# A change to a kernel

A Trainium2 kernel in raw Bass for eight cores. Each change is traced through the code before it is run; then its result is given, and at the end why.

## The inputs

From the reference program:

~~~python
D_MODEL = 1024
BATCH = 8
SEQ = 2048
DEPTH = 2
DEC_BATCH = 128
DEC_SEQ = 1
A_WIDTH = D_MODEL * 3 // 8
A_DK = 64
A_DV = 64
A_HEADS = A_WIDTH // A_DK
B_WIDTH = D_MODEL * 3 // 8
B_DV = 64
B_HEADS = B_WIDTH // B_DV
B_DK = B_DV // 2
B_QK = B_HEADS * B_DK
GLA_RANK = 16
GLA_TAU = 16.0
C_WIDTH = D_MODEL - A_WIDTH - B_WIDTH
C_GROUP = 16
C_GROUPS = C_WIDTH // C_GROUP
C_STATE = 64
MIX_WIDTH = A_WIDTH + B_WIDTH + C_WIDTH
CHUNK = 64
NORM_EPS = 1e-6
IN_SIZES = (A_WIDTH, A_WIDTH, A_WIDTH, A_WIDTH, B_QK, B_QK, B_WIDTH, B_WIDTH, GLA_RANK, C_WIDTH, C_WIDTH)
IN_TOTAL = sum(IN_SIZES)
def setup_inputs(seed: int = 0) -> dict:
    key = jax.random.key(seed)
    ks = jax.random.split(key, 32)
    f32 = jnp.float32
    def nrm(k, shape, scale):
        return jax.random.normal(k, shape, f32) * scale
    log_dt = jax.random.uniform(ks[20], (DEPTH, C_GROUPS), f32,
                                minval=math.log(1e-3), maxval=math.log(1e-1))
    a_im = math.pi * jnp.arange(C_STATE, dtype=f32)
    return {
        'x_prompt': nrm(ks[0], (BATCH, SEQ, D_MODEL), 1.0),
        'x_sample': nrm(ks[1], (DEC_BATCH, DEC_SEQ, D_MODEL), 1.0),
        'state_hgrn': nrm(ks[2], (DEPTH, DEC_BATCH, A_HEADS, A_DK, A_DV), 0.5),
        'state_gla': nrm(ks[3], (DEPTH, DEC_BATCH, B_HEADS, B_DK, B_DV), 1.0),
        'state_s5_re': nrm(ks[4], (DEPTH, DEC_BATCH, C_GROUPS, C_STATE), 0.5),
        'state_s5_im': nrm(ks[5], (DEPTH, DEC_BATCH, C_GROUPS, C_STATE), 0.5),
        'norm_g': 1.0 + nrm(ks[6], (DEPTH, D_MODEL), 0.02),
        'w_in': nrm(ks[7], (DEPTH, D_MODEL, IN_TOTAL), D_MODEL ** -0.5),
        'hg_lb_logits': nrm(ks[8], (DEPTH, A_WIDTH), 0.5),
        'hg_norm_g': 1.0 + nrm(ks[9], (DEPTH, A_WIDTH), 0.02),
        'gla_w2': nrm(ks[10], (DEPTH, GLA_RANK, B_QK), GLA_RANK ** -0.5),
        'gla_b2': nrm(ks[11], (DEPTH, B_QK), 0.01),
        'gla_norm_g': 1.0 + nrm(ks[12], (DEPTH, B_WIDTH), 0.02),
        's5_A_re': -0.5 + nrm(ks[13], (DEPTH, C_GROUPS, C_STATE), 0.01),
        's5_A_im': a_im + nrm(ks[14], (DEPTH, C_GROUPS, C_STATE), 0.01),
        's5_B_re': nrm(ks[15], (DEPTH, C_GROUPS, C_STATE, C_GROUP), (2 * C_GROUP) ** -0.5),
        's5_B_im': nrm(ks[16], (DEPTH, C_GROUPS, C_STATE, C_GROUP), (2 * C_GROUP) ** -0.5),
        's5_C_re': nrm(ks[17], (DEPTH, C_GROUPS, C_GROUP, C_STATE), C_STATE ** -0.5),
        's5_C_im': nrm(ks[18], (DEPTH, C_GROUPS, C_GROUP, C_STATE), C_STATE ** -0.5),
        's5_D': nrm(ks[19], (DEPTH, C_WIDTH), 1.0),
        's5_log_dt': log_dt,
        's5_w_glu': nrm(ks[21], (DEPTH, C_WIDTH, C_WIDTH), C_WIDTH ** -0.5),
        's5_b_glu': nrm(ks[22], (DEPTH, C_WIDTH), 0.01),
        'w_out': nrm(ks[23], (DEPTH, MIX_WIDTH, D_MODEL), MIX_WIDTH ** -0.5),
        'final_norm_g': 1.0 + nrm(ks[24], (D_MODEL,), 0.02),
    }
~~~

## The kernel

This version passes the check below. Parts that the changes do not touch are left out, as marked.

~~~python
import math
import numpy as np
import ml_dtypes
from contextlib import ExitStack
import concourse.bass as bass
import concourse.mybir as mybir
from concourse.bass_utils import run_bass_kernel_spmd
F32 = mybir.dt.float32
BF16 = mybir.dt.bfloat16
I32 = mybir.dt.int32
AF = mybir.ActivationFunctionType
ALU = mybir.AluOpType
AX = mybir.AxisListType
NCORES = 8
D = 1024
INT = 3216
EPS = 1e-6
NT = 16
NP = NT // 2
NL = 2
NMT = 5
BUBBLE = 1
C_G = (0, 96, 192, 304)
W_G = (96, 96, 112, 96)
C_FA, C_QA, C_ZC, C_UC, C_IA, C_VB, C_ZA, C_ZB = 400, 784, 1168, 1424, 1680, 2064, 2448, 2832
# ... lines 26 to 32 stand in the diff
for _n, _w in (("Are", 8), ("Aim", 8), ("ldt", 8), ("Br", 128), ("Bi", 128), ("Cr", 128), ("Ci", 128), ("lb0", 3), ("lb1", 3),
               ("gain", 6), ("b2", 2), ("bglu", 2), ("Dc", 2), ("D4", 8), ("lbh0", 64), ("lbh1", 64), ("b2bh", 32)):
    PAR[_n] = (_o, _w)
    _o += _w
NPAR = _o
NCB = 128 + 128 + 520 + 768
NCF = 65 + 9 + 2 + 3
LN_QS = math.log(32 ** -0.5)
TWO_PI = 2.0 * math.pi
def make_consts():
    p = np.arange(128)
    cb = np.zeros((128, NCB), np.float32)
    cb[:, 0:128] = np.eye(128)
    cb[:, 128:256] = p[:, None] <= p[None, :]
    cb[:, 256:776] = (np.arange(520) % 65 != 0)[None, :]
    cb[:, 776:1544] = (np.arange(768) % 128 != 0)[None, :]
    cf = np.zeros((128, NCF), np.float32)
# ... lines 50 to 94 left out
def build():
    nc = bass.Bass("TRN2", target_bir_lowering=False, dynamic_dma_scratch_size=8192)
    es = ExitStack()
    with es:
        NTOK = NT * 128
        NTOT = NT * NL
# ... lines 101 to 229 left out
            o, w = PAR[name]
            return PR[0:rows, o:o + w]
        act_p = Steps(s["act_p"], ["th", "dt", "lnc", "sin", "mag", "Bm0", "Bm1", "Bm2", "Bm3", "Tm0", "Tm1", "Tm2", "Tm3"])
        dve_p = Steps(s["dve_p"], ["dl", "c", "grid", "F", "pow", "Gp", "Tm"])
        pool_p = Steps(s["pool_p"], ["Cm%d" % j for j in range(6)])
        pe_p = Steps(s["pe_p"], ["Bm0", "Bm1", "Bm2", "Bm3", "Tm0", "Tm1", "Tm2", "Tm3"])
        act_s = Steps(s["act_s"], ["sq", "hT", "thn", "q", "v", "qkG", "rb", "z", "vb", "za", "zb", "zc", "uc", "eG", "yg", "th", "mT"])
        dve_s = Steps(s["dve_s"], ["xs", "hk", "gz", "gq", "R0", "R1", "x1", "x1b", "R2", "R3", "ys", "R4", "R5", "R6", "R7", "ms0", "R8", "R9",
                                   "R10", "R11", "ms1", "oc", "ob0", "ob1", "mix", "r0", "r1"])
        pool_s = Steps(s["pool_s"], ["rstd"] + [n + str(k) for k in range(12) for n in "SP"] + ["rs0", "rs1"])
        pe_s = Steps(s["pe_s"], ["xT", "FA", "QA", "IA", "G", "rb", "z", "VB", "ZA", "ZB", "ZC", "UC", "Bu", "y", "gl", "mT", "o0", "o1"])
        SST = [(0, k) for k in range(8)] + [(1, k) for k in range(4)]
        LAST = pos(NP * NL - 1) + 2
        TAIL = (NP, NP)
        def tensor_program(pe):
            own = Own(s["pe_own"])
# ... lines 246 to 252 stand in the diff
                    ri, half = n // 2, n % 2
                    pe.wait_ge(*freed["A%d" % (n % 2)])
                    for q in range(8):
                        i = pe.transpose(bf(A[n % 2])[:, q * 128:(q + 1) * 128],
                                         Gp[:, ri, q, 4 - 4 * half:8 - 4 * half, :].rearrange("p k e -> p (k e)"), ident)
                    i.then_inc(*pe_p.up("Bm%d" % n))
                    freed["A%d" % (n % 2)] = act_p.at("Bm%d" % n, l)
            def tables_T(l):
                pe.wait_ge(*pool_p.at("Cm5", l))
                for n in range(4):
                    pe.wait_ge(*freed["A%d" % (n % 2)])
                    for q in (2 * n, 2 * n + 1):
                        o = A[n % 2][:, (q % 2) * 256:(q % 2) * 256 + 256]
                        for ri in range(2):
                            pe.matmul(o[:, 128:256], lhsT=Gp[:, ri, q, 0:4, :].rearrange("p k e -> p (k e)"),
                                      rhs=Cm[:, ri, q, 1:5, :].rearrange("p k e -> p (k e)"), start=(ri == 0), stop=(ri == 1))
# ... lines 269 to 280 left out
            def x_transposes(T):
                a = BANK["x"]
                pe.wait_ge(s["xs"], T + 1)
                pe.wait_ge(*freed["A%d" % a])
                for k in range(8):
                    i = pe.transpose(bf(A[a])[:, k * 128:(k + 1) * 128], xs[:, k * 128:(k + 1) * 128], ident)
                i.then_inc(s["xT"], 1)
                freed["A%d" % a] = s["hT"], T + 1
            def feature(P, name, n, cols, ready, evac):
                a = BANK[name][n]
                weights_ready(P, ready)
# ... lines 292 to 294 left out
                    for k in range(8):
                        i = pe.matmul(A[a][0:w, b * 256:(b + 1) * 256], lhsT=win[:, k, c:c + w], rhs=hT[P % 2][:, k, :],
                                      start=(k == 0), stop=(k == 7))
                i.then_inc(s[name], 1)
                freed["A%d" % a] = s[evac], 2 * P + n + 1
            def blocks_G(P, part=(0, 1)):
                for n in part:
                    feature(P, "G", n, list(zip(C_G, W_G))[2 * n:2 * n + 2], 8, "GLe")
            def blocks_FA(P):
                feature(P, "FA", 0, [(C_FA, 128), (C_FA + 128, 128)], 8, "thn")
                feature(P, "FA", 1, [(C_FA + 256, 128)], 8, "thn")
            def blocks_QA(P):
                feature(P, "QA", 0, [(C_QA, 128), (C_QA + 128, 128)], 16, "qs")
                feature(P, "QA", 1, [(C_QA + 256, 128)], 16, "qs")
            def blocks_ZU(P):
                feature(P, "ZU", 0, [(C_ZC, 128), (C_ZC + 128, 128)], 16, "ZUe")
# ... lines 311 to 317 stand in the diff
                                  start=(k == 0), stop=(k == 7))
                i.then_inc(s["T%d" % n], 1)
                freed["A%d" % a] = s["T%de" % n], T + 1
            def lg(P):
                pe.wait_ge(s["GLe"], 2 * P + 2)
                pe.wait_ge(s["w2l"], 16 * (P // NP + 1))
                pe.wait_ge(*freed["M"])
                for b in range(2):
                    i = pe.matmul(M[0:96, b * 256:(b + 1) * 256], lhsT=w2s[96:112, b * 96:(b + 1) * 96], rhs=rbT[96:112, :],
                                  tile_position=(96, 0))
                i.then_inc(s["lg"], 1)
                freed["M"] = s["lgx"], P + 1
            def att_H(T):
                P, t = T // 2, slice(T % 2 * 128, T % 2 * 128 + 128)
                pe.wait_ge(s["Hk"], P + 1)
                pe.wait_ge(*freed["R0"])
# ... lines 334 to 432 left out
                    pe.matmul(o, lhsT=T4[:, q, 0, :], rhs=U4[:, r, kc, :, :].rearrange("p h n -> p (h n)"), start=True, stop=False)
                    pe.matmul(o[:, 64:128], lhsT=T4[:, q, 1, :], rhs=U4[:, r, kc, 0, :], start=False, stop=False)
                    for half in range(2):
                        for ri in range(2):
                            i = pe.matmul(o[:, half * 64:half * 64 + 64], lhsT=Cm[:, ri, q, 1 + 4 * half:5 + 4 * half, :].rearrange("p k e -> p (k e)"),
                                          rhs=X[:, ri, q, :], start=False, stop=(half == 1 and ri == 1))
                i.then_inc(s["yq"], 1)
                freed[b] = s["yg"], 2 * Q + kc + 1
            def s5_glu(Q, kc):
                pe.wait_ge(s["y4"], 256 * (Q + 1))
                pe.wait_ge(s["wgll"], 16 * (Q // 4 + 1))
                pe.wait_ge(*freed["S"])
                for k in range(2):
                    i = pe.matmul(S[:, :], lhsT=wgl[:, k, kc * 128:(kc + 1) * 128], rhs=yg[:, k, :], start=(k == 0), stop=(k == 1))
                i.then_inc(s["gl"], 1)
                freed["S"] = s["th"], 2 * Q + kc + 1
# ... lines 449 to 455 stand in the diff
                for k in range(8):
                    w = mixT[:, T % NMT, k, :] if k < 6 else oc[:, k - 6, (T % 4) * 128:(T % 4 + 1) * 128]
                    i = pe.matmul(OB(T, n), lhsT=w, rhs=wout[:, k, n * 512:(n + 1) * 512], start=(k == 0), stop=(k == 7))
                i.then_inc(s["o%d" % n], 1)
                freed[a] = s["r%d" % n], T + 1
            def sample_x(l):
                pe.wait_ge(*dve_s.at("xs", l))
                pe.wait_ge(*freed["A0"])
                for k in range(8):
                    i = pe.transpose(bf(A[0])[:, k * 16:(k + 1) * 16], sxb[:, k * 128:(k + 1) * 128], ident[0:16, 0:16])
                i.then_inc(*pe_s.up("xT"))
                freed["A0"] = act_s.at("hT", l)
            def sample_in(l):
                pe.wait_ge(*act_s.at("hT", l))
                def tok(a, c, n, name, after):
                    pe.wait_ge(*freed["A%d" % a])
# ... lines 472 to 475 left out
                tok(1, C_FA, 384, "FA", "thn")
# ... lines 477 to 542 left out
            for i in range(-2, LAST + 1):
                Pm2, Pm1, P0, P1, P2 = (pair_at(i + d) for d in (-2, -1, 0, 1, 2))
                Qi = P0 // 2 if P0 is not None and P0 % 2 else None
                Qo = Pm1 // 2 if Pm1 is not None and Pm1 % 2 else None
                Qg = Qo if i != NP else None
                G = [i - pos(NP * l) for l in range(NL)]
                if Qo is not None and Qo % 4 < 3:
                    s5_out(Qo, 0)
                    s5_out(Qo, 1)
                if P0 is not None:
                    blk_T(2 * P0, 0)
                    blk_T(2 * P0, 1)
                if Qi is not None:
                    s5_in(Qi, 0)
                if P0 is not None:
                    att_H(2 * P0)
                    k_transposes(2 * P0)
                    blk_T(2 * P0, 2)
                if P1 is not None:
                    blocks_G(P1, (0,))
                if P0 is not None:
                    att_G(2 * P0)
                    state(2 * P0)
                if Qi is not None:
                    s5_in(Qi, 1)
                if P1 is not None:
# ... lines 569 to 574 stand in the diff
                    out_H(2 * P0)
                    out_G(2 * P0)
                    att_H(2 * P0 + 1)
                    k_transposes(2 * P0 + 1)
                if P2 is not None and i != NP:
                    x_transposes(2 * P2)
                if P1 is not None:
                    blocks_FA(P1)
                if Qg is not None:
                    s5_glu(Qg, 0)
                if P0 is not None:
                    att_G(2 * P0 + 1)
                    for n in range(3):
                        blk_T(2 * P0 + 1, n)
                    state(2 * P0 + 1)
                if Qg is not None:
                    s5_glu(Qg, 1)
                for l in range(NL):
                    if G[l] == 4:
                        sample_s5(l)
                if P1 is not None:
                    blocks_QA(P1)
                if P1 is not None:
                    blocks_ZU(P1)
# ... lines 599 to 605 stand in the diff
                    out_H(2 * P0 + 1)
                    out_G(2 * P0 + 1)
                if P0 is not None and P0 % NP == NP - 1:
                    s5_out(P0 // 2, 0)
                    s5_out(P0 // 2, 1)
                for l in range(NL):
                    if G[l] == 2:
                        sample_x(l)
                    elif G[l] == 4:
                        sample_y(l)
                    elif G[l] == 6:
                        sample_glu(l)
                if Pm2 is not None:
                    for n in range(2):
# ... lines 620 to 632 stand in the diff
                    if G[l] == 0:
                        tables_B(l)
                        tables_T(l)
                if G[0] == TAIL[0]:
                    sample_out(0)
        def scalar_program(a):
            own = Own(s["act_own"])
            def act(out, in_, func, **kw):
                return a.activation(out=out, in_=in_, func=func, **kw)
            def silu_set():
                a.preload_act_table_set("silu_and_others")
            def lnexp_set():
                a.preload_act_table_set("natural_log_exp_and_others")
            def tables_lb(l):
                a.wait_ge(*dve_p.at("dl", l))
                act(hs[:, 0:3], hs[:, 0:3], AF.Tanh, scale=0.5)
                act(c1h[:, :], c1h[:, :], AF.Tanh, scale=0.5).then_inc(*act_p.up("th"))
                lnexp_set()
                act(pv(l, "ldt"), pv(l, "ldt"), AF.Exp).then_inc(*act_p.up("dt"))
                a.wait_ge(*dve_p.at("c", l))
                act(lnc[:, :], c1[:, :], AF.Ln).then_inc(*act_p.up("lnc"))
# ... lines 654 to 677 left out
            def square_x(T):
                a.wait_ge(s["ldx"], 16 * (T + 1))
                a.wait_ge(s["xT"], T)
                a.wait_ge(s["sqy"], max(0, T - T % 2 - NT - 8))
                act(xs[:, :], xin[:, :], AF.Square, accum_out=rs_x[:, 0:1]).then_inc(s["sqx"], 1)
            def move_hT(T):
                P, c = T // 2, T % 2
                a.wait_ge(s["xT"], T + 1)
                a.wait_ge(s["T2"], max(0, T - 3))
                act(hT[P % 2][:, :, c * 128:(c + 1) * 128], bf(A[BANK["x"]]).rearrange("p (k t) -> p k t", k=8), AF.Copy).then_inc(s["hT"], 1)
            def tanh_f(P, n):
                b = A[BANK["FA"][n]]
                a.wait_ge(s["FA"], 2 * P + n + 1)
# ... lines 691 to 710 left out
            def move_ZU(P, n):
                Q, h = P // 2, P % 2
                a.wait_ge(s["ZU"], 2 * P + n + 1)
                a.wait_ge(s["oc"], max(0, Q - 1))
                src = A[BANK["ZU"][n]][:, :].rearrange("p (b n s) -> p b s n", b=2, s=8)
# ... lines 716 to 719 left out
            def move_T(T, n):
# ... lines 721 to 723 left out
                if T == NT:
# ... lines 725 to 740 left out
            def move_mix(T):
                a.wait_ge(s["mxT"], T + 1)
                a.wait_ge(s["o1"], max(0, T - NMT + 1))
                if T in (4, NT):
                    a.wait_ge(*dve_p.at("Gp", T // NT))
                    a.wait_ge(*pool_p.at("Cm5", T // NT))
# ... lines 747 to 788 left out
            def tanh_glu(Q, kc):
                a.wait_ge(s["gl"], 2 * Q + kc + 1)
                a.wait_ge(s["oc"], Q)
                a.wait_ge(s["tg"], Q + kc)
                act(th, S[:, :], AF.Tanh, scale=0.5, bias=hbg[:, kc:kc + 1]).then_inc(s["th"], 1)
            def square_y(T, nx):
                a.wait_ge(s["r1"], T + 1)
                a.wait_ge(s["r0"], T + 1)
                a.wait_ge(s["fin"], max(0, T - NT - 1))
                a.wait_ge(s["xT"], nx)
                a.wait_ge(s["sqy"], T - NT)
# ... lines 800 to 806 left out
            def sample_in(l):
                a.wait_ge(*pe_s.at("FA", l))
# ... lines 809 to 850 left out
            def sample_sq2(l):
                a.wait_ge(*dve_s.at("r1", l))
                act(TT[0:16, 0:512].bitcast(BF16), sx, AF.Square, accum_out=ssm[0:16, 0:1]).then_inc(s["ssq2"], 1)
            a.wait_ge(s["ld_c"], 48)
            for i in range(-2, LAST + 1):
                Pm2, Pm1, P0, P1, P2 = (pair_at(i + d) for d in (-2, -1, 0, 1, 2))
                Qo = Pm1 // 2 if Pm1 is not None and Pm1 % 2 else None
                Qg = Qo if i != NP else None
                G = [i - pos(NP * l) for l in range(NL)]
                last = P0 is not None and P0 % NP == NP - 1
                if Qo is not None and Qo % 4 < 3:
                    a.preload_act_table_set("gelu_apprx_tanh_and_others")
                    gelu(Qo, 0)
                    gelu(Qo, 1)
                    for l in range(NL):
                        if G[l] == 6:
# ... lines 867 to 874 stand in the diff
                if P0 is not None:
                    move_k(2 * P0)
                    move_T(2 * P0, 2)
                if P2 is not None and i != NP:
                    square_x(2 * P2)
                if i == -2:
                    tables_lb(0)
                    silu_set()
                for l in range(NL):
                    if G[l] == 2:
                        sample_sq(l)
                if P1 is not None:
                    move_G(P1, 0)
# ... lines 888 to 893 stand in the diff
                    square_y(2 * (Pm2 - 1) + 1, NTOT)
                if P0 is not None:
                    square_o(2 * P0)
                    move_k(2 * P0 + 1)
                if P2 is not None and i != NP:
                    move_hT(2 * P2)
                if P1 is not None:
                    tanh_f(P1, 0)
                    tanh_f(P1, 1)
                if Qg is not None:
                    tanh_glu(Qg, 0)
                if P0 is not None:
                    for n in range(3):
                        move_T(2 * P0 + 1, n)
                if Qg is not None:
                    tanh_glu(Qg, 1)
                if G[1] == TAIL[1]:
                    sample_sq2(1)
                if P2 is not None and i != NP:
                    square_x(2 * P2 + 1)
                if P1 is not None:
                    silu_q(P1, 0)
                    silu_q(P1, 1)
                if P1 is not None:
                    move_ZU(P1, 0)
                    move_ZU(P1, 1)
                for l in range(NL):
                    if G[l] == 6:
                        sample_tanh(l)
                if i == -2:
                    move_hT(2 * P2 + 1)
                    tables_sin(0)
# ... lines 926 to 933 stand in the diff
                    gelu(P0 // 2, 0)
                    gelu(P0 // 2, 1)
                    move_mix(2 * P0)
                else:
                    lnexp_set()
                if P1 is not None:
# ... lines 940 to 952 stand in the diff
                for l in range(NL):
                    if G[l] == 2:
                        sample_hT(l)
                if P2 is not None and i not in (-2, NP):
                    move_hT(2 * P2 + 1)
                nx = NTOT if P2 is None else 2 * P2 + 2
                if Pm2 is not None and Pm2 >= NP and not last:
# ... lines 960 to 967 stand in the diff
                if Pm2 is not None and Pm2 >= NP and not last:
                    square_y(2 * Pm2 + 1, nx)
                for l in range(NL):
                    if G[l] == 2:
                        silu_set()
                        sample_in(l)
                    if G[l] == 0:
                        move_tables(l)
                if G[0] == TAIL[0]:
                    sample_mT(0)
        def vector_program(v):
            own = Own(s["dve_own"])
            def serial(i):
                i.then_inc(*own.up())
                v.wait_ge(*own.now())
            def mul(out, x, y):
# ... lines 984 to 1002 left out
            def tables_lb(l):
                v.wait_ge(s["ldp"], 16 * (l + 1))
                sub(hs[:, 0:3], pv(l, "lb1"), pv(l, "lb0"))
                sub(c1h[:, :], pv(l, "lbh1", 96), pv(l, "lbh0", 96))
                scale(nb2[:, :], pv(l, "b2", 96), -1.0)
                v.tensor_copy(out=b2h[:, :], in_=pv(l, "b2bh", 96))
                v.tensor_copy(out=gcol[:, :], in_=pv(l, "gain")).then_inc(*dve_p.up("dl"))
                v.wait_ge(*act_p.at("th", l))
                if l == 0:
                    v.memset(hs[:, 0:3], -1.0)
                    serial(v.memset(c1h[:, :], -1.0))
                affine(c0[:, :], hs[:, 0:3], 0.25, 0.75)
                affine(nc1[:, :], hs[:, 0:3], 0.25, -0.25)
                affine(c1[:, :], hs[:, 0:3], -0.25, 0.25)
                affine(c0h[:, :], c1h[:, :], 0.25, 0.75)
                affine(c1h[:, :], c1h[:, :], -0.25, 0.25).then_inc(*dve_p.up("c"))
# ... lines 1019 to 1040 left out
            def tables_F(l):
                s1, s2, sm = S1_, S2_, SM[l]
                v.wait_ge(*act_p.at("mag", l))
                e3, m3 = s2[:, 0:520].rearrange(q65, q=8), s1[:, 0:520].rearrange(q65, q=8)
                mul(ER[:, :, :], e3[:, :, 1:65], FR[:, :, 1:65])
                serial(stt(EI[:, :, :], e3[:, :, 1:65], -1.0, FI[:, :, 1:65], ALU.mult, ALU.mult))
                mul(FR[:, :, :], FR[:, :, :], m3)
                mul(FI[:, :, :], FI[:, :, :], m3).then_inc(*dve_p.up("F"))
                Pr, Pi, mg = sm[:, 96:168], sm[:, 168:240], s2[:, 592:664]
                mul(Pr, Pr, mg)
                serial(mul(Pi, Pi, mg))
                scale(sm[:, 240:312], Pr, -1.0)
                scale(sm[:, 312:384], Pi, -1.0).then_inc(*dve_p.up("pow"))
                v.wait_ge(*dve_p.at("pow", l))
                Pr3, Pi3 = Pr.rearrange(k8, k=9), Pi.rearrange(k8, k=9)
                v.tensor_copy(out=a1[:, 0, :], in_=Pr3[:, 1, :])
                v.tensor_copy(out=a1[:, 1, :], in_=Pi3[:, 1, :])
# ... lines 1058 to 1118 left out
            def scale_win(l, c):
                v.wait_ge(s["win%d" % c], 32 * (l + 1))
                for k in range(8):
                    w_ = win[:, k, CHUNKS[c][0]:CHUNKS[c][1]]
                    scale(w_, w_, ng[:, l * 8 + k:l * 8 + k + 1]).then_inc(s["wsc"], 1)
            def scale_wout(l):
                v.wait_ge(s["wout"], 32 * (l + 1))
                for k in range(6):
                    scale2(wout[:, k, :], wout[:, k, :], gcol[:, k:k + 1], 8.0).then_inc(s["wsc"], 1)
            def scans(P):
                l3 = lf[:, :].rearrange("p (j t) -> p j t", j=6)
                g3 = lgp[:, :].rearrange("p (j t) -> p j t", j=4)
                v.wait_ge(s["lf"], P + 1)
                serial(v.tensor_reduce(out=hs[:, :], in_=l3[:, :, 0:64], axis=AX.X, op=ALU.add))
                serial(sub(l3[:, :, 0], l3[:, :, 0], hs[:, :]))
                v.tensor_tensor_scan(out=lf[:, :], data0=hmask, data1=lf[:, :], initial=0.0, op0=ALU.mult, op1=ALU.add).then_inc(s["Hb"], 1)
                v.wait_ge(s["lgp"], P + 1)
                serial(v.tensor_reduce(out=gs[:, :], in_=g3[:, :, 0:64], axis=AX.X, op=ALU.add))
                serial(sub(g3[:, :, 0], g3[:, :, 0], gs[:, :]))
                v.tensor_tensor_scan(out=lgp[:, :], data0=hmask[0:96, 0:512], data1=lgp[:, :], initial=0.0, op0=ALU.mult, op1=ALU.add).then_inc(s["Gb"], 1)
# ... lines 1139 to 1156 left out
            def state_in(T):
                d, c = dd[T // 2 % 2], T % 2
                if T % NT == 0:
# ... lines 1160 to 1257 left out
            def final(T):
                v.wait_ge(s["rsy"], T - NT + 1)
# ... lines 1260 to 1329 left out
            v.memset(attG[64:128, :, :, 0:64], 0.0).then_inc(s["init"], 1)
            v.wait_ge(s["ld_c"], 48)
            v.wait_ge(s["init"], 2)
            for i in range(-2, LAST + 1):
                Pm2, Pm1, P0, P1 = (pair_at(i + d) for d in (-2, -1, 0, 1))
                Qi = P0 // 2 if P0 is not None and P0 % 2 else None
                Qo = Pm1 // 2 if Pm1 is not None and Pm1 % 2 else None
                Qg = Qo if i != NP else None
                G = [i - pos(NP * l) for l in range(NL)]
                last = P0 is not None and P0 % NP == NP - 1
                if i == -2:
                    tables_lb(0)
                    tables_bias(0)
                    tables_EF(0)
                    scale_win(0, 0)
                    tables_F(0)
                    scale_win(0, 1)
# ... lines 1347 to 1364 stand in the diff
                    final(2 * (Pm2 - 1))
                if P0 is not None:
                    qk_tilde(P0)
                    state_decay(P0)
                    state_in(2 * P0)
                Pm3 = pair_at(i - 3)
                if P0 is None and Pm3 is not None and Pm3 >= NP:
                    final(2 * Pm3 + 1)
                for l in range(NL):
                    if G[l] == 1:
                        tables_D(l)
                    elif G[l] == 5:
                        sample_read(l, 5)
                    elif G[l] == 7:
                        sample_read(l, 11)
                if P0 is not None:
# ... lines 1381 to 1435 left out
                if last:
                    if P0 < NP:
                        scale_win(1, 0)
                    reduce_o(2 * P0 + 1)
                if Pm2 is not None:
                    residual(2 * Pm2)
                for l in range(NL):
                    if G[l] == 4:
                        sample_read(l, 3)
                    elif G[l] == 6:
                        sample_read(l, 9)
                if P1 is not None and i != NP:
                    scans(P1)
                for l in range(NL):
                    if G[l] == 4:
                        sample_ys(l)
# ... lines 1452 to 1458 stand in the diff
                    if G[l] == 4:
                        sample_read(l, 4)
                    elif G[l] == 6:
                        sample_read(l, 10)
                if P0 is not None and not last:
                    reduce_o(2 * P0 + 1)
                if G[1] == TAIL[1]:
                    sample_final()
                if Pm2 is not None and Pm2 >= NP and not last:
                    final(2 * Pm2)
                for l in range(NL):
                    if G[l] == 3:
# ... lines 1471 to 1478 stand in the diff
        def gpsimd_program(p):
            own = Own(s["pool_own"])
            def serial(i):
                i.then_inc(*own.up())
                p.wait_ge(*own.now())
            def power(out, x, n):
                r, c = x.shape
# ... lines 1486 to 1492 stand in the diff
                for h in range(2):
                    p.dma_start(out=win[:, 4 * h:4 * h + 4, c0_:c1_], in_=w_in[l, :, 4 * h:4 * h + 4, c0_:c1_]).then_inc(s["win%d" % c], 16)
            def weights_out(l):
                p.wait_ge(s["o1"], NT * l)
                if l:
                    p.wait_ge(*pe_s.at("o1", l - 1))
                for h in range(2):
                    p.dma_start(out=wout[:, 4 * h:4 * h + 4, :], in_=w_out[l, :, 4 * h:4 * h + 4, :]).then_inc(s["wout"], 16)
            def weights_gate(l):
                p.wait_ge(s["lg"], NP * l)
                if l:
                    p.wait_ge(*pe_s.at("z", l - 1))
                p.dma_start(out=w2s[96:112, :], in_=w2[l, :, :]).then_inc(s["w2l"], 16)
            def weights_glu(l):
                p.wait_ge(s["gl"], 8 * l)
                if l:
                    p.wait_ge(*pe_s.at("gl", l - 1))
                p.dma_start(out=wgl[:, :, :].rearrange("p k e -> p (k e)"), in_=wglu[l, :, :]).then_inc(s["wgll"], 16)
            def tables_C(l, k0, ri):
                k8, k16 = "p (k q) -> p k q", "p (k q c) -> p k q c"
                p.wait_ge(*dve_p.at("pow", l))
                p.wait_ge(s["yq"], 8 * l)
                sm = SM[l]
                Pr3, Pi3 = sm[:, 96:168].rearrange(k8, k=9), sm[:, 168:240].rearrange(k8, k=9)
                nr3, ni3 = sm[:, 240:312].rearrange(k8, k=9), sm[:, 312:384].rearrange(k8, k=9)
                Cr, Ci = (pv(l, n).rearrange("p (q c) -> p q c", q=8) for n in ("Cr", "Ci"))
                a_, b_ = (t.rearrange(k16, k=3, q=8) for t in PT)
                sh = [128, 3, 8, 16]
                Pa, Xa, Pb, Xb = ((Pr3, Cr, ni3, Ci), (nr3, Ci, ni3, Cr))[ri]
                p.tensor_tensor(out=a_, in0=Pa[:, k0:k0 + 3, :].unsqueeze(3).broadcast_to(sh), in1=Xa.unsqueeze(1).broadcast_to(sh), op=ALU.mult)
                serial(p.tensor_tensor(out=b_, in0=Pb[:, k0:k0 + 3, :].unsqueeze(3).broadcast_to(sh), in1=Xb.unsqueeze(1).broadcast_to(sh),
                                       op=ALU.mult))
                for h in range(2):
                    p_ = slice(64 * h, 64 * h + 64)
                    i = p.tensor_tensor(out=Cm[p_, ri, :, k0:k0 + 3, 16 * h:16 * h + 16].rearrange("p q k c -> p k q c"), in0=a_[p_], in1=b_[p_], op=ALU.add)
                i.then_inc(*pool_p.up("Cm%d" % (k0 // 3 * 2 + ri)))
                p.wait_ge(*pool_p.at("Cm%d" % (k0 // 3 * 2 + ri), l))
# ... lines 1530 to 1550 left out
            def scale_x(T):
                p.wait_ge(s["sqx"], T + 1)
                serial(power(rs_x[:, 1:2], rs_x[:, 0:1], D))
                p.tensor_scalar(out=xs[:, :], in0=xin[:, :], scalar1=rs_x[:, 1:2], scalar2=D ** 0.5, op0=ALU.mult,
                                op1=ALU.mult).then_inc(s["xs"], 1)
# ... lines 1556 to 1559 left out
            def rstd_y(T):
                p.wait_ge(s["sqy"], T - NT + 1)
# ... lines 1562 to 1564 left out
            weights_gate(0)
            weights_glu(0)
            for c in range(2):
                weights_in(0, c)
            p.memset(Gp[:, :, :, :, :].rearrange("p r q k e -> p (r q k e)"), 0.0).then_inc(s["Gz"], 1)
            p.wait_ge(s["init"], 1)
            for i in range(-2, LAST + 1):
                Pm2, P0, P2 = (pair_at(i + d) for d in (-2, 0, 2))
                if i == NP - 1:
                    weights_gate(1)
                    weights_in(1, 0)
                    weights_in(1, 1)
                if i == NP + 2:
                    weights_glu(1)
                    weights_out(1)
                G = [i - pos(NP * l) for l in range(NL)]
                for l in range(NL):
# ... lines 1582 to 1592 stand in the diff
                        power(ssm[0:16, 2:3], ssm[0:16, 0:1], D).then_inc(*pool_s.up("rstd"))
                    elif G[l] == 7:
                        for m in range(2):
                            p.wait_ge(*dve_s.at("ms%d" % m, l))
                            power(ssm[0:96, 5 + m:6 + m], ssm[0:96, 3 + m:4 + m], 64).then_inc(*pool_s.up("rs%d" % m))
                    elif G[l] in (4, 6):
# ... lines 1599 to 1614 stand in the diff
                    weights_out(0)
                for l in range(NL):
                    if G[l] in (4, 6):
                        sample_state(l, 3 * G[l] - 8)
                        sample_state(l, 3 * G[l] - 7)
                if i == -1:
                    for k0 in (0, 3, 6):
                        for ri in range(2):
                            tables_C(0, k0, ri)
                if i == NP + 1:
                    tables_C(1, 6, 0)
                    tables_C(1, 6, 1)
                if i == NP:
                    p.wait_ge(s["ss_y"], 16)
                    p.memset(Gp[:, :, :, :, :].rearrange("p r q k e -> p (r q k e)"), 0.0).then_inc(s["Gz"], 1)
                last = P0 is not None and P0 % NP == NP - 1
                if G[1] == TAIL[1]:
                    rstd_y(2 * (Pm2 - 1))
                    rstd_y(2 * (Pm2 - 1) + 1)
# ... lines 1634 to 1642 left out
        def sync_program(sp):
# ... lines 1644 to 1647 left out
            def x_load(T):
                l = T // NT
                sp.wait_ge(s["xs"], T)
                if l:
                    sp.wait_ge(s["sty%d" % (T % 2)], 16 * ((T - NT) // 2 + 1))
                sp.dma_start(out=xin[:, :], in_=(y0 if l else xp)[(T % NT) * 128:(T % NT + 1) * 128, :]).then_inc(s["ldx"], 16)
            def r_load(T):
                l = T // NT
                if T < NTOT - 2:
                    sp.wait_ge(s["sty%d" % (T % 2)], 16 * (T // 2))
                else:
                    sp.wait_ge(s["xs"], NTOT)
                    sp.wait_ge(s["T2"], NTOT - 2)
                sp.dma_start(out=XR(T), in_=(y0 if l else xp)[(T % NT) * 128:(T % NT + 1) * 128, :]).then_inc(s[LDR(T)[0]], 16)
            def y_store(T):
                if T >= NT:
                    sp.wait_ge(s["fin"], T - NT + 1)
# ... lines 1665 to 1669 left out
                sp.dma_start(out=dst[(T % NT) * 128:(T % NT + 1) * 128, :], in_=XR(T)).then_inc(s["sty%d" % (T % 2)], 16)
# ... lines 1671 to 1718 left out
                sp.dma_start(out=so_[:, m * 384:(m + 1) * 384], in_=scr_o[m].rearrange("(b h) v -> b (h v)", h=6)).then_inc(s["ldo"], 16)
            sp.dma_start(out=cb[:, :], in_=cb_d[:, :]).then_inc(s["ld_c"], 16)
            sp.dma_start(out=cf[:, :], in_=cf_d[:, :]).then_inc(s["ld_c"], 16)
            sp.dma_start(out=ng[:, :], in_=normg[:, :]).then_inc(s["ld_c"], 16)
            params(0)
            for i in range(-2, LAST + 1):
                Pm2, Pm1, P0, P1, P2 = (pair_at(i + d) for d in (-2, -1, 0, 1, 2))
                G = [i - pos(NP * l) for l in range(NL)]
                if P2 is not None:
                    x_load(2 * P2)
                if i == NP - 1:
                    params(1)
                for l in range(NL):
                    if G[l] == TAIL[l]:
                        sp.wait_ge(s["X"], 4 * l + 4)
                        head_in(l, 0)
                        head_in(l, 1)
# ... lines 1736 to 1741 stand in the diff
                Pm3 = pair_at(i - 3)
                if Pm3 is not None:
                    y_store(2 * Pm3)
                if Pm2 is not None and Pm2 < NP * NL - 1:
                    r_load(2 * Pm2)
                for l in range(NL):
# ... lines 1748 to 1754 stand in the diff
                if Pm2 is not None and Pm2 < NP * NL - 1:
                    r_load(2 * Pm2 + 1)
                for l in range(NL):
                    if G[l] in (4, 6):
                        for k in range(3 * G[l] - 11, 3 * G[l] - 9):
                            state_store(l, k)
                            state_load(l, k + 3)
                if P1 is not None and P1 % 2:
                    u_out(P1 // 2)
                for l in range(NL):
                    if G[l] == 1:
                        sp.wait_ge(s["X"], 4 * l + 1)
                        if l:
                            sp.wait_ge(s["ss_y"], 16)
                        sp.dma_start(out=sx_in, in_=(y0s if l else xsm)[:, :]).then_inc(s["ld_xs"], 16)
                    elif G[l] == 2:
# ... lines 1771 to 1819 left out
def kernel_impl(inp):
# ... lines 1821 to 1870 left out
    y_prompt = np.stack([R[c]["yp"] for c in range(NCORES)], 0).reshape(8, NT * 128, D)
# ... lines 1872 to 1882 left out
~~~

## The check

Each version is built for the chip and then run in the instruction-level simulator with its race detector on. The run must end, and the outputs must be finite and agree with the reference within bounds. A version can fail by a data race, a semaphore race, a deadlock, NaN or inf, wrong values, a read of memory that it has not written, or a refusal by the build. The simulator fills memory that was never written with NaN and refuses most reads of bytes that still belong to an earlier tile.

## Change 1, to the kernel above

~~~diff
--- before.py
+++ after.py
@@ -26,7 +26,7 @@
 COLS = np.concatenate([np.arange(a, b) for a, b in (
     (1536, 1632), (1728, 1824), (1632, 1728), (2688, 2704), (1824, 1920), (384, 768), (0, 384), (2960, 3216),
     (2704, 2960), (768, 1152), (1920, 2304), (1152, 1536), (2304, 2688))])
-CHUNKS = ((0, 784), (784, 1680), (1680, 3216))
+CHUNKS = ((0, 784), (784, 1680), (1680, 2192), (2192, 2704), (2704, 3216))
 BANK = {"T": (0, 1, 0), "G": (1, 0), "FA": (0, 1), "QA": (1, 0), "ZU": (1, 0), "o": (0, 1), "x": 1}
 PAR = {}
 _o = 0
@@ -246,7 +246,7 @@
             freed = {k: (s["Wc"], 0) for k in ("A0", "A1", "M", "S", "R0", "R1", "O")}
             def weights_ready(P, n):
                 if P % NP == 0:
-                    pe.wait_ge(s["wsc"], 30 * (P // NP) + n)
+                    pe.wait_ge(s["wsc"], 46 * (P // NP) + n)
             def tables_B(l):
                 pe.wait_ge(*dve_p.at("Gp", l))
                 for n in range(4):
@@ -311,7 +311,7 @@
                 feature(P, "ZU", 1, [(C_UC, 128), (C_UC + 128, 128)], 16, "ZUe")
             def blk_T(T, n):
                 P, c, a = T // 2, T % 2, BANK["T"][n]
-                weights_ready(P, 24)
+                weights_ready(P, 24 + 8 * n)
                 pe.wait_ge(*freed["A%d" % a])
                 for k in range(8):
                     i = pe.matmul(A[a][:, :], lhsT=hT[P % 2][:, k, c * 128:(c + 1) * 128], rhs=win[:, k, C_IA + 512 * n:C_IA + 512 * n + 512],
@@ -449,7 +449,7 @@
             def out_proj(T, n):
                 a = "A%d" % BANK["o"][n] if T % 2 else "R%d" % n
                 if n == 0:
-                    weights_ready(T // 2, 30)
+                    weights_ready(T // 2, 46)
                     pe.wait_ge(s["mxe"], T + 1)
                     pe.wait_ge(s["oc"], T // 4 + 1)
                 pe.wait_ge(*freed[a])
@@ -569,6 +569,8 @@
                     blocks_G(P1, (1,))
                 if Pm1 is not None:
                     mix_transposes(2 * Pm1 + 1)
+                if i == NP:
+                    x_transposes(2 * P2)
                 if G[1] == TAIL[1]:
                     sample_out(1)
                 if P0 is not None:
@@ -599,7 +601,6 @@
                 if P1 is not None:
                     lg(P1)
                 if i == NP:
-                    x_transposes(2 * P2)
                     s5_glu(Qo, 0)
                     s5_glu(Qo, 1)
                 if P0 is not None:
@@ -620,13 +621,11 @@
                         out_proj(2 * Pm2, n)
                 if P0 is not None:
                     mix_transposes(2 * P0)
-                if P2 is not None and i != NP:
+                if P2 is not None:
                     x_transposes(2 * P2 + 1)
                 if Pm2 is not None:
                     for n in range(2):
                         out_proj(2 * Pm2 + 1, n)
-                if i == NP:
-                    x_transposes(2 * P2 + 1)
                 for l in range(NL):
                     if G[l] == 2:
                         sample_in(l)
@@ -867,8 +866,7 @@
                             sample_gelu(l)
                 silu_set()
                 if i == NP:
-                    tables_lb(1)
-                    silu_set()
+                    square_x(2 * P2)
                 if P0 is not None:
                     move_T(2 * P0, 0)
                     move_T(2 * P0, 1)
@@ -888,6 +886,10 @@
                     move_G(P1, 1)
                 if Pm1 is not None:
                     move_mix(2 * Pm1 + 1)
+                if i == NP:
+                    move_hT(2 * P2)
+                    tables_lb(1)
+                    silu_set()
                 if G[1] == TAIL[1]:
                     sample_mT(1)
                     square_y(2 * (Pm2 - 1), NTOT)
@@ -926,8 +928,10 @@
                     lnexp_set()
                     tables_mag(0)
                 if i == NP:
+                    tanh_glu(Qo, 0)
                     tables_sin(1)
-                    square_x(2 * P2)
+                    tanh_glu(Qo, 1)
+                    square_x(2 * P2 + 1)
                 if last:
                     square_o(2 * P0 + 1)
                     a.preload_act_table_set("gelu_apprx_tanh_and_others")
@@ -940,13 +944,8 @@
                     log_f(P1)
                     log_g(P1)
                 if i == NP:
-                    move_hT(2 * P2)
-                    silu_set()
-                    tanh_glu(Qo, 0)
-                    tanh_glu(Qo, 1)
-                    square_x(2 * P2 + 1)
-                    lnexp_set()
                     tables_mag(1)
+                    move_hT(2 * P2 + 1)
                 if P0 is not None and not last:
                     move_mix(2 * P0)
                     square_o(2 * P0 + 1)
@@ -960,8 +959,6 @@
                     square_y(2 * Pm2, nx)
                 if P1 is not None:
                     exps(P1)
-                if i == NP:
-                    move_hT(2 * P2 + 1)
                 for l in range(NL):
                     if G[l] == 4:
                         sample_eG(l)
@@ -1347,18 +1344,21 @@
                     tables_B(0)
                 if i == -1:
                     scale_win(0, 2)
-                if i == NP:
-                    tables_lb(1)
                 if Pm1 is not None and P0 is None:
                     mix(2 * Pm1 + 1)
                 if i == NP:
+                    scale_win(1, 1)
+                    tables_lb(1)
+                if i == NP:
                     tables_EF(1)
                     sample_mix(0)
-                    scans(P1)
+                    for c in (2, 3, 4):
+                        scale_win(1, c)
                     s5_gate(Qo, 0)
                     s5_gate(Qo, 1)
                     tables_bias(1)
-                    scale_win(1, 2)
+                    scans(P1)
+                    tables_F(1)
                 if G[1] == TAIL[1]:
                     sample_mix(1)
                     sample_res(1)
@@ -1452,7 +1452,6 @@
                 if Pm2 is not None:
                     residual(2 * Pm2 + 1)
                 if i == NP:
-                    tables_F(1)
                     tables_B(1)
                     sample_res(0)
                 for l in range(NL):
@@ -1471,8 +1470,6 @@
                         sample_keys(l)
                 if i == 0:
                     scale_wout(0)
-                if i == NP - 1:
-                    scale_win(1, 1)
                 if i == NP + 2:
                     scale_wout(1)
             final(NTOT - 1)
@@ -1486,7 +1483,7 @@
                 serial(p.tensor_scalar(out=x, in0=x, scalar1=n * EPS, scalar2=None, op0=ALU.add))
                 return p.tensor_tensor(out=out, in0=x, in1=mhalf[0:r, 0:c], op=ALU.pow)
             def weights_in(l, c):
-                p.wait_ge(s[("FA", "ZU", "T2")[c]], NT * l)
+                p.wait_ge(s[("FA", "ZU", "T0", "T1", "T2")[c]], NT * l)
                 if l:
                     p.wait_ge(*pe_s.at("UC", l - 1))
                 c0_, c1_ = CHUNKS[c]
@@ -1582,11 +1579,11 @@
                     if G[l] in (4, 6):
                         sample_state(l, 3 * G[l] - 12)
                         sample_state(l, 3 * G[l] - 11)
+                if P2 is not None:
+                    scale_x(2 * P2)
                 if i == NP + 1:
                     tables_C(1, 0, 0)
                     tables_C(1, 0, 1)
-                if P2 is not None:
-                    scale_x(2 * P2)
                 for l in range(NL):
                     if G[l] == 2:
                         p.wait_ge(*act_s.at("sq", l))
@@ -1599,16 +1596,18 @@
                         sample_state(l, 3 * G[l] - 10)
                 if i == NP + 1:
                     tables_C(1, 3, 0)
-                    tables_C(1, 3, 1)
                 if P0 is not None:
                     rstd_o(2 * P0)
+                if i == NP + 1:
+                    tables_C(1, 3, 1)
                 for l in range(NL):
                     if G[l] in (4, 6):
                         sample_state(l, 3 * G[l] - 9)
                 if P2 is not None:
                     scale_x(2 * P2 + 1)
                 if i == NP - 1:
-                    weights_in(1, 2)
+                    for c in (2, 3, 4):
+                        weights_in(1, c)
                 if i == -2:
                     weights_in(0, 2)
                 if i == -1:
@@ -1736,6 +1735,8 @@
                         sp.dma_start(out=sx, in_=(y0s if l else xsm)[:, :]).then_inc(s["ld_xs"], 16)
                 if Pm1 is not None and Pm1 % 2:
                     y_back(Pm1 // 2)
+                if i == NP:
+                    x_load(2 * P2 + 1)
                 if Pm2 == NP * NL - 2:
                     r_load(NTOT - 2)
                     r_load(NTOT - 1)
@@ -1748,7 +1749,7 @@
                     if G[l] in (4, 6):
                         state_store(l, 3 * G[l] - 12)
                         state_load(l, 3 * G[l] - 9)
-                if P2 is not None:
+                if P2 is not None and i != NP:
                     x_load(2 * P2 + 1)
                 if Pm3 is not None:
                     y_store(2 * Pm3 + 1)
~~~

### Trace

1. The diff, hunk by hunk.
 - `CHUNKS` goes from 3 to 5 entries; old columns 1680..3216 become three of 512. Indices `c` = 3, 4 and the names `win3`, `win4` come into use.
 - `weights_ready`: per-layer stride on `wsc` goes from 30 to 46.
 - `blk_T`: threshold goes from 24 to `24 + 8 * n`.
 - `out_proj`: threshold goes from 30 to 46.
 - TensorE at `i == NP`: `x_transposes(2 * P2)` (bank A1) moves before the tail, and `x_transposes(2 * P2 + 1)` joins the common path.
 - ScalarE at `i == NP`: `square_x`, `move_hT`, `tables_lb(1)`, `tanh_glu`, `tables_mag(1)` are reordered.
 - VectorE at `i == NP`: `scale_win(1, 1)`, `tables_lb(1)`, chunks 2 to 4 of layer 1, `scans`, `tables_F(1)` are reordered.
 - GpSimd: `weights_in` waits on `("FA", "ZU", "T0", "T1", "T2")[c]`; `scale_x` and `tables_C(1, ..)` are reordered; layer 1 loads chunks 2, 3, 4.
 - SP: `x_load(2 * P2 + 1)` moves earlier at `i == NP`.

2. Does the new split cover `win`? The pieces are 784, 896, 512, 512 and 512 columns, ending at 3216 = `INT`. `blk_T` reads `C_IA + 512 * n` with `C_IA` = 1680: n = 0 reads 1680..2192 (chunk 2), n = 1 reads 2192..2704 (chunk 3), n = 2 reads 2704..3216 (chunk 4). The buffer is unchanged, so no space question arises. The split itself is sound.

3. What does `wsc` need to reach? `scale_win(l, c)` increments `wsc` by 1 for each of 8 k, and `scale_wout(l)` by 1 for each of 6. Five chunks plus the output weights give 5 * 8 + 6 = 46 per layer, which matches the new constants. Three chunks plus the output weights give 24 + 6 = 30, the old constant, so the old count has no hidden extra increment.

4. Are all five chunks scaled in layer 0? The printed VectorE code at `i == -2` has `scale_win(0, 0)` and `scale_win(0, 1)`. At `i == -1` it has only `scale_win(0, 2)`, a context line of the diff. `for c in (2, 3, 4): scale_win(1, c)` serves layer 1 only. Part of the VectorE loop is left out, but an unchanged `scale_win(0, 3)` there would have indexed past the old three-entry `CHUNKS`, and the old total of 30 leaves it no room. So after `i == -1`, `wsc` = 24.

5. Are chunks 3 and 4 loaded in layer 0? GpSimd issues `for c in range(2): weights_in(0, c)` before its loop, and at `i == -2` still `weights_in(0, 2)` alone. The new loop over (2, 3, 4) stands under `if i == NP - 1` and passes l = 1. Columns 2192..3216 of `win` are therefore neither loaded nor scaled for layer 0. A NaN read is the first thing to ask about, but `blk_T` has a wait in front of the matmul, so the wait is met first.

6. First trip of TensorE with P0 = 0. `G[0] == 0` triggers the layer 0 tables around the start; the trip at issue is the one where P0 = 0.
 - `blk_T(0, 0)`: P % NP == 0, so the wait is `wsc >= 24`, which is met.
 - `blk_T(0, 1)`: the wait is `wsc >= 32`. Available: 24, or 30 once `scale_wout(0)` has run at `i == 0`. Neither meets 32.
 The only later increments are layer 1's `scale_win(1, 0)` in the `last` branch with `P0 < NP`, that is P0 = NP - 1 = 7, and those after it.

7. Could VectorE run ahead to that layer 1 increment? In the P0 = 0 trip VectorE issues `scans(P1)` with P1 = 1, whose first line is `v.wait_ge(s["lf"], P + 1)`, so 2. That comes from `log_f(P1)` on ScalarE. ScalarE in the same trip must first pass `tanh_f(1, 0)`, which waits `s["FA"] >= 2 * P + n + 1` = 3. `FA` for pair 1 is raised by `blocks_FA(P1)`, which TensorE issues after `blk_T(0, 1)`. Pair 0 gives only FA = 2. ScalarE also has `move_T(0, 1)` ahead of it, and its body is left out, but the FA wait suffices.

8. The cycle then reads: TensorE waits for `wsc` 32; `wsc` moves only through VectorE; VectorE waits at `lf` 2 at the latest; ScalarE waits at FA 3; FA 3 needs TensorE. `scale_wout(0)` comes after `scans` in VectorE's trip, so `wsc` stays at 24. Even with it, 30 < 32. The outcome does not depend on DMA timing or on how engines interleave.

9. Are the names `win3` and `win4` defined? `weights_in(1, 3)` increments `s["win3"]` and `scale_win(1, 3)` waits on it. The lines that create `s` are left out; whether they follow the length of `CHUNKS` is not visible. A missing name would stop the build, but that cannot be rested on.

10. Layer 1 order, briefly. With base 46, `scale_win(1, 0)` would bring 54, chunk 1 gives 62, chunks 2 to 4 give 70, 78 and 86, and `scale_wout(1)` gives 92. Waits of 46 + 8, 46 + 16, 46 + 24 + 8n and 46 + 46 match that order. `weights_in(1, c)` waits T0, T1, T2 >= 16, meaning every layer 0 tile has finished that block. This part agrees with itself.

11. The bubble trip `i == NP` (P2 = NP + 1 = 9, T = 18, taking one bubble from `BUBBLE = 1`). TensorE's `x_transposes(18)` waits `xs >= 19`; ScalarE's `square_x(18)` sits earlier in its own trip. `move_hT(18)` waits xT 19 and T2 >= 15, which covers tile 14, whose half of `hT[1]` it overwrites. `tanh_glu(Qo, 1)` follows `tables_sin(1)`, and VectorE's `s5_gate` follows `tables_EF(1)`; the bodies of `tables_EF` and `s5_gate` are left out, so the pairing is only plausible. The early `x_load(19)` waits `xs` 19 and `sty1` 32, and `y_store(3)` was due long before. None of this is reached.

12. Weighing. The layer 0 code loads and scales three of five chunks while TensorE waits for increments of chunks 3 and 4. That fault is certain on every schedule and comes in the first pair of the first layer, before the reordered bubble. The possible missing semaphore name rests on unseen lines and ranks second. The forecast is a hang: TensorE stops at `wsc >= 32` in `blk_T(0, 1)`, and ScalarE and VectorE stop behind it.

Verdict before the run: it deadlocks (chance of passing: 2 in 100).

### Result

The version deadlocked.

~~~text
DeadlockException: Deadlock detected!
simulate(): machine quiescent with 5 timeline(s) still parked — deadlock:
  Core 0: PE waits for DVE, DVE waits for PE.
  Core 0: PE is stuck at I-6315 (EventSemaphore, just before kernel.py:317): wsc (Sem209) is 24 and must be >= 32. DVE I-3949 (TensorScalarPtr, kernel.py:989) would add 1, but comes 83 instructions after I-3866, where DVE is stuck; 51 more instructions would add to it.
  Core 0: DVE is stuck at I-3866 (EventSemaphore, just before kernel.py:981): Hat (Sem214) is 0 and must be >= 1. PE I-6333 (Matmult, kernel.py:337) would add 1, but comes 18 instructions after I-6315, where PE is stuck; 31 more instructions would add to it.
  Core 0: SP is stuck at I-57 (EventSemaphore, just before kernel.py:1652): xs (Sem110) is 4 and must be >= 5. PL I-890 (TensorScalarPtr, kernel.py:1551) would add 1, but comes 5 instructions after I-885, where PL is stuck; 27 more instructions would add to it.
  Core 0: PL is stuck at I-885 (EventSemaphore, just before kernel.py:1483): sqx (Sem160) is 4 and must be >= 5. ACT I-1731 (Activation, kernel.py:640) would add 1, but comes 12 instructions after I-1719, where ACT is stuck; 27 more instructions would add to it.
  Core 0: ACT is stuck at I-1719 (EventSemaphore, just before kernel.py:640): T1 (Sem168) is 0 and must be >= 1. PE I-6324 (Matmult, kernel.py:317) would add 1, but comes 9 instructions after I-6315, where PE is stuck; 31 more instructions would add to it.
~~~

## Trying a fix

Steps 4 to 6 found this fault: `wsc` stops at 24 = 3 * 8 and `blk_T(0, 1)` needs 32. The message puts VectorE at `Hat`, earlier than step 7's `lf`. Layer 0 must both load and scale chunks 3 and 4, in chunk order.

~~~diff
--- before.py
+++ after.py
@@ -1344,5 +1344,6 @@
                     tables_B(0)
                 if i == -1:
-                    scale_win(0, 2)
+                    for c in (2, 3, 4):
+                        scale_win(0, c)
                 if Pm1 is not None and P0 is None:
                     mix(2 * Pm1 + 1)
@@ -1610,5 +1611,6 @@
                         weights_in(1, c)
                 if i == -2:
-                    weights_in(0, 2)
+                    for c in (2, 3, 4):
+                        weights_in(0, c)
                 if i == -1:
                     weights_out(0)
~~~

Layer 0 then raises `wsc` to 24, 32 and 40, and `scale_wout(0)` brings 46, the base of layer 1. The loads give `win3` and `win4` 32 each, so layer 1's wait for 64 can be met. The build already accepted both names. The remaining risk is the reordered bubble at `i == NP`, which no run has reached: its printed waits form no cycle, but several table bodies and buffer overlaps are left out. Chance of passing: 84 in 100.

The patched version passed the check.

The run confirms that the counts close and that the check finds no second fault behind the first, the reordered trip `i == NP` included; it was not a run on a chip. The patch cures the fault: layer 0 really loads and scales columns 2192..3216. It gives up no part of the change and adds no wait beyond those that go with the two missing chunks. Neither hunk was tested alone.

## Why change 1 failed

A wait on a running count needs as many increments as it asks for from work that does not itself lie behind the wait. Here `weights_ready` is the wait, and the increments come from `scale_win` and `scale_wout`. Before the change one threshold of 24 stood for all three blocks of `blk_T`, and three literal calls per layer supplied exactly that. On a chip the same wait would have no other source, so it would be expected to hang too (not run).

The trace in hindsight. Steps 4 to 6 decided it, and they hold.

Step 8's "VectorE waits at `lf` 2 at the latest" holds as an upper bound; the message shows DVE stuck earlier, on `Hat`. Its "ScalarE waits at FA 3" is false as the actual stop: ACT stopped earlier, on `T1`, likely in the `move_T(0, 1)` that step 7 mentions. Step 8's cycle through `lf` and FA is thus a later link than the reported one, though it closes as well.

Step 9's doubt is settled by the failing version itself: it was built with `weights_in(1, 3)` and `scale_win(1, 3)` in it and reached the simulator. Step 11 partly rested on left-out bodies; the patched version keeps that reordering and passed.

To carry over. When a list of weight chunks is split and the semaphore thresholds are raised to match, count the increments at every call site for each layer, including calls with a literal index that the diff leaves untouched.
